# A change to a kernel

A Trainium2 kernel in raw Bass. Each change is traced through the code before it is run; then its result is given, and at the end why.

## The inputs

From the reference program:

~~~python
D_MODEL = 1024
BATCH = 1
SEQ = 256
DEPTH = 1
DIFF_HEADS = D_MODEL // 256
DIFF_QK_DIM = 64
DIFF_V_DIM = 2 * DIFF_QK_DIM
DIFF_WIDTH = DIFF_HEADS * DIFF_V_DIM
MOBA_HEADS = D_MODEL // 128
MOBA_HEAD_DIM = 64
MOBA_WIDTH = MOBA_HEADS * MOBA_HEAD_DIM
MOBA_BLOCK = 256
MOBA_TOPK = 3
MIX_WIDTH = DIFF_WIDTH + MOBA_WIDTH
Q_BLOCK = 128
DIFF_QK_COLS = DIFF_HEADS * 2 * DIFF_QK_DIM
IN_COLS = 2 * DIFF_QK_COLS + DIFF_WIDTH + 3 * MOBA_WIDTH
REL_BUCKETS = 32
REL_MAX_DIST = 128
N_BIAS_COLS = 2 * DIFF_HEADS + MOBA_HEADS
PEER_HEADS = 8
PEER_NKEYS = 128
PEER_N_EXPERTS = PEER_NKEYS * PEER_NKEYS
PEER_KEY_DIM = 128
PEER_TOPK = 16
PEER_CHUNK = 128
NORM_EPS = 1e-6
NEG_INF = -1e30
kernel_name = 'hymba_diffattn_moba_peer_block'
_drawn_inputs = setup_inputs
def setup_inputs(seed: int = 0) -> dict:
    key = jax.random.key(seed)
    ks = jax.random.split(key, 18)
    D = D_MODEL
    f32 = jnp.float32
    nrm = lambda k, shape, s: jax.random.normal(k, shape, f32) * s
    return {
        'x': nrm(ks[0], (BATCH, SEQ, D), 1.0),
        'c': nrm(ks[1], (BATCH, D), 1.0),
        'rel_bias': nrm(ks[2], (REL_BUCKETS, N_BIAS_COLS), 0.5),
        'w_ada': nrm(ks[3], (DEPTH, D, 6 * D), D ** -0.5),
        'b_ada': nrm(ks[4], (DEPTH, 6 * D), 0.02),
        'norm1_g': 1.0 + nrm(ks[5], (DEPTH, D), 0.05),
        'w_in': nrm(ks[6], (DEPTH, D, IN_COLS), D ** -0.5),
        'diff_lambda': nrm(ks[7], (DEPTH, 4, DIFF_QK_DIM), 0.1),
        'diff_subln_g': 1.0 + nrm(ks[8], (DEPTH, DIFF_V_DIM), 0.05),
        'w_out': nrm(ks[9], (DEPTH, MIX_WIDTH, D), MIX_WIDTH ** -0.5),
        'norm2_g': 1.0 + nrm(ks[10], (DEPTH, D), 0.05),
        'peer_wq': nrm(ks[11], (DEPTH, D, PEER_HEADS * 2 * PEER_KEY_DIM), D ** -0.5),
        'peer_keys': nrm(ks[12], (DEPTH, PEER_HEADS, 2, PEER_NKEYS, PEER_KEY_DIM), PEER_KEY_DIM ** -0.5),
        'peer_u': nrm(ks[13], (DEPTH, PEER_N_EXPERTS, D), D ** -0.5),
        'peer_v': nrm(ks[14], (DEPTH, PEER_N_EXPERTS, D), PEER_HEADS ** -0.5),
        'final_g': 1.0 + nrm(ks[15], (D,), 0.05),
    }
def setup_inputs(seed=0):
    import zlib
    import numpy as np
    out = dict(_drawn_inputs(seed))
    spreads = {}
    factors = {}
    for name, (base, spread) in spreads.items():
        noise = np.random.default_rng([zlib.crc32(name.encode()), seed]).standard_normal(out[name].shape)
        drawn = base * np.exp(spread * noise) if base else spread * noise
        out[name] = __import__('jax').numpy.asarray(drawn.astype(out[name].dtype))
    for name, factor in factors.items():
        out[name] = (out[name] * factor).astype(out[name].dtype)
    return out
~~~

## The kernel

This version passes the check below. Parts that the changes do not touch are left out, as marked.

~~~python
from contextlib import ExitStack
import concourse.bass as bass
from concourse import mybir
P = 128
D = 1024
SEQ = 256
DC = D // P
TT = SEQ // P
DIFF_HEADS = 4
MOBA_HEADS = 8
DH = 64
GW = 256
# ... lines 13 to 21 left out
BLOCKS = 128
STREAM = 2 * BLOCKS
RAW = 5
HI = 3
WS = 3
WHOLE = 6
HALVED = (7, 8)
SPLIT = {"win0": 3, "win1a": 6}
LATE = 11
LAST = 4
EXP_AT = 38
POOL_LOW = 46
# ... lines 34 to 39 stand in the diff
NG = SEQ // GT
GP = 2
GATE_SCALE = 2.0 ** 14
EPS = 1e-6
MASKED = -1e30
LAMBDA_INIT = 0.8 - 0.6
QK_SCALE = DH ** -0.5
TABLE = P - 1 + SEQ
LOG_BUCKETS = [16, 19, 21, 24, 27, 31, 35, 40, 46, 52, 59, 67, 77, 87, 99, 113]
PIECE = DC * D
ALU = mybir.AluOpType
ACT = mybir.ActivationFunctionType
# ... lines 52 to 60 left out
def hybrid_peer_layer(nc, x, c_col, c_row, rel_t, w_mod, w_gate, cols, b_row, lam, final_g,
                      w_in, w_out, wq, keys_t, u_t, v_b, out):
    base = (nc.sbuf_base + 31) // 32 * 32
    with ExitStack() as ctx:
        ctx.enter_context(nc.sbuf_tensor("arena", [P, 52900], F32))
        def at(name, word, shape, dt=F32):
            return nc.alloc_sbuf_tensor_at(name, shape, dt, offset=base + 4 * word)
        def sem(name):
            return ctx.enter_context(nc.semaphore(name))
        R = [0, PIECE, 2 * PIECE, 3 * PIECE, 4 * PIECE]
        RAW0, X0, M0, G20, S0 = 40960, 45056, 47104, 51200, 52224
        act = at("act", 0, [P, BLOCKS, SEQ])
# ... lines 73 to 79 left out
        place = {"win0": R[4], "win1a": R[1] + 4096, "win1b": R[0], "win2": R[2], "wo": R[4], "wq0": R[2], "wq1": R[0]}
        wide_of = {n: D // 2 if n in ("win1a", "win1b") else D for n in place}
        full = {n: at(n, w, [P, DC, wide_of[n]]) for n, w in place.items()}
        low_of = {n: at(n + "_low", place[n], [P, DC, wide_of[n]], F32R) for n in ("win0", "win1a", "win1b", "win2", "wo", "wq0", "wq1")}
        first_high = {"win0": [at(f"win0_high{n}", R[3] + 1024 + 2048 * n, [P, D], F32R) for n in range(2)],
                      "win1a": [at(f"win1a_high{n}", R[3] + 6144 + 512 * n, [P, D // 2], F32R) for n in range(2)]}
        step_high = [at(f"step_high{n}", w, [P, DC, GW], F32R) for n, w in enumerate((R[3] + 4096, R[4]))]
        high_of = [at(f"high{n}", w, [P, DC, GW], F32R) for n, w in enumerate((R[3], R[3] + 2048, M0))]
        hh = at("hh", R[1], [P, 2, DC, SEQ], F32R)
        logit = at("logit", R[1] + 4096, [P, 2, 2, SEQ])
        prob = at("prob", R[1] + 5120, [P, 2, 2, SEQ])
        probT = at("probT", R[1] + 6144, [P, 2, 4, P])
        g1b = at("g1b", R[1] + 7168, [P, D])
        qk = at("qk", R[3], [P, 2 * PAIRS, SEQ])
# ... lines 94 to 98 left out
        qT = at("qT", R[3] + 4096, [P, LISTS, SEQ])
# ... lines 100 to 114 left out
        end_split = at("end_split", 9216, [P, 2, SEQ], F32R)
        peer = at("peer", 4096, [P, TT, D])
        hi_t = at("hi", R[4], [P, HI, D], F32R)
        h2r = at("h2r", R[4] + 4096, [P, 2, DC, SEQ], F32R)
        corr = at("corr", R[4] + 2048, [P, 2, 2, SEQ])
# ... lines 120 to 129 left out
        hT = at("hT", RAW0 + 2048, [P, DC, SEQ])
        xs = at("xs", X0, [P, TT, D])
        bias = at("bias", M0, [P, MAPS, SEQ])
        diff_out = at("diff_out", M0, [P, TT, 512])
        head_junk = at("head_junk", M0 + 1024, [P, TT * DIFF_HEADS, P])
        keys = at("keys", M0 + 2048, [P, LISTS, KEYS])
        wsplit = at("wsplit", M0, [P, WS, 2, SEQ], F32R)
        gelu_out = at("gelu_out", M0 + 1024, [P, 2, SEQ])
        iota_t = at("iota_t", M0, [P, GQ, KEYS, PT], F16)
        oh2 = at("oh2", M0 + 256, [P, 2, GQ, KEYS, PT], F16)
        keys_h = at("keys_h", M0 + 768, [P, 2, SEQ], F16)
        chosenT = at("chosenT", M0 + 1536, [P, 3, SEQ])
# ... lines 142 to 147 stand in the diff
        ones = at("ones", S0 + 256, [P, P])
        small = [S0 + 384]
        def sm(name, shape):
            n = 1
            for s in shape[1:]:
                n *= s
            t = at(name, small[0], shape)
            small[0] += (n + 7) // 8 * 8
            return t
        ccol = sm("ccol", [P, DC])
        cact = sm("cact", [P, DC])
        small_cols = sm("small_cols", [P, 6 * DC + 1])
# ... lines 160 to 174 left out
        rsum = sm("rsum", [P, UNITS, 2])
        eps_col = sq[:, 3, 0:1]
        rlam = sm("rlam", [P, TT * DIFF_HEADS])
        hsq = sm("hsq", [P, TT * DIFF_HEADS])
        hrs = sm("hrs", [P, TT * DIFF_HEADS])
        assert small[0] <= S0 + 676
        banks = ctx.enter_context(nc.psum_tensor("banks", [P, 8, 512], F32))
        bank = [banks[:, n, :] for n in range(8)]
        scratch = nc.dram_tensor("bias_table", [MAPS, TABLE], F32, kind="Internal")
        c_in, small_in, lam_sem, rel_in, g1row_in, g2row_in, fin_in = map(
            sem, ("c_in", "small_in", "lam_sem", "rel_in", "g1row_in", "g2row_in", "fin_in"))
        x_in = [sem(f"x_in{t}") for t in range(TT)]
# ... lines 187 to 193 stand in the diff
        table_built, table_out, out_done = map(sem, ("table_built", "table_out", "out_done"))
        bias_in = [sem(f"bias_in{n}") for n in range(2)]
        const_ready, ones_ready, pool_step = map(sem, ("const_ready", "ones_ready", "pool_step"))
        cact_ready, squared, rooted, lam_exp, lam_ready = map(
            sem, ("cact_ready", "squared", "rooted", "lam_exp", "lam_ready"))
        v_step = sem("v_step")
        ada_step, sc2_read, sh2_read = map(sem, ("ada_step", "sc2_read", "sh2_read"))
        line_ready, line_spread = map(sem, ("line_ready", "line_spread"))
        crow_in, crow_ready, sc1_ready, sh1_ready, mod_ready = map(
            sem, ("crow_in", "crow_ready", "sc1_ready", "sh1_ready", "mod_ready"))
        var_ready, acc_ready, rows_ready, rows_read = map(sem, ("var_ready", "acc_ready", "rows_ready", "rows_read"))
        row_high = {n: sem(f"{n}_row_high") for n in ("win0", "win1a")}
        row_low = {n: sem(f"{n}_row_low") for n in ("win0", "win1a")}
        hh_high, hh_low, step_ready, step_low = map(sem, ("hh_high", "hh_low", "step_ready", "step_low"))
        chunk_done = sem("chunk_done")
        rstd_ready, xn_ready = map(sem, ("rstd_ready", "xn_ready"))
        xT_ready, hT_ready, proj_out = map(sem, ("xT_ready", "hT_ready", "proj_out"))
        group_high, group_low, out_low, query_low, group_done = map(
            sem, ("group_high", "group_low", "out_low", "query_low", "group_done"))
        scores_ready, logits_ready, max_ready, exp_done, attn_ready = map(
            sem, ("scores_ready", "logits_ready", "max_ready", "exp_done", "attn_ready"))
        pT_ready, pT_out, pv_done, pv_out, head_sq, nat_ready = map(
            sem, ("pT_ready", "pT_out", "pv_done", "pv_out", "head_sq", "nat_ready"))
        mixT_ready, mix_high, mix_split, x1_ready = map(sem, ("mixT_ready", "mix_high", "mix_split", "x1_ready"))
        first_rows_done, second_left, second_right = map(sem, ("first_rows_done", "second_left", "second_right"))
        x2T_ready, h2T_even, h2T_odd, h2_high, h2_split = map(
            sem, ("x2T_ready", "h2T_even", "h2T_odd", "h2_high", "h2_split"))
        q_out, q_corr, q_sum, s_ready, s_out = map(sem, ("q_out", "q_corr", "q_sum", "s_ready", "s_out"))
        gate_max, gate_exp, chosen_ready, cT_ready, cT_out = map(
# ... lines 223 to 228 stand in the diff
            sem, ("wh_ready", "wl_ready", "peer_ready", "x2_ready", "final_ready", "weighed", "right_ready"))
        block = ctx.enter_context(nc.Block())
        GROUPS = [(n, col) for n in ("win0", "win1a", "win1b", "win2", "wo", "wq0", "wq1")
                  for col in range(0, wide_of[n], GW)]
        N_IN, N_OUT = 12, 4
        WO, WQ = N_IN, N_IN + N_OUT
        GIVES = [(kind, n * (GW if kind == "v" else 2)) for n in range(4) for kind in "qkv"]
        STEPS = [(g, e, quarter) for g in range(WHOLE, N_IN) for e in range(2) for quarter in range(4)]
        FIRST = 4
        FILL = [4] * LATE
        assert FIRST + sum(FILL) == len(STEPS) and len(FILL) == LATE
        def steps_at(a):
# ... lines 241 to 246 stand in the diff
            return a // 8, a // 2 % TT, a // 4 % 2 * 2 + a % 2
        def score_banks(a):
            return (4, 5) if a % 2 else (0, 1)
        def pT_bank(a):
            return 3 if a == UNITS - 2 else 2
        def whole_bank(g):
            return (0, 1, 2, 5, 6, 7)[g]
        def x_place(c):
            return 3 + c // 2 % 2, c % 2 * SEQ
        def high_at(n):
            return end_high[:, :] if n == STREAM - 1 else hi_t[:, n % HI, :]
        def split_at(j):
            return end_split[:, :, :] if j == BLOCKS - 1 else wsplit[:, j % WS]
# ... lines 260 to 263 left out
        def gated_before(n):
            return GT * min(max(n - GATE_AT, 0), NG)
        def g_bank(g):
            return (6, 7, 2, 3)[g % 4]
        def place_pairs(c):
            return c // 2, c % 2 * SEQ
# ... lines 270 to 272 left out
        def _(sp):
            def load(name, dst, src):
                sp.dma_start(dst[:, :, :], src).then_inc(loaded[name], 16)
# ... lines 276 to 282 left out
            def load_win(c):
                sp.dma_start(full["win0"][:, c, :], w_in[0][:, c, :]).then_inc(win0_in[c], 16)
                sp.dma_start(full["win1a"][:, c, :], w_in[1][:, c, 0:D // 2]).then_inc(win1a_in[c], 16)
            def load_bias(kind):
                m = kind * UNITS // 2
                sp.dma_start(bias[:, m:m + MAPS // 2, :],
                             bass.AP(tensor=scratch, offset=m * TABLE, ap=[[1, P], [TABLE, MAPS // 2], [1, SEQ]])
# ... lines 290 to 330 left out
            for n in range(STREAM):
                if n >= RAW:
                    sp.wait_ge(block_used, n - RAW + 1)
                sp.dma_start(raw[n % RAW][:, :], u_t[n] if n < BLOCKS else v_b[n - BLOCKS]
                             ).then_inc(raw_full[n % RAW], 16)
            sp.wait_ge(wl_ready, BLOCKS)
            sp.wait_ge(wh_ready, BLOCKS)
# ... lines 338 to 349 left out
        def _(pool):
# ... lines 351 to 361 left out
            for n, lo in enumerate(LOG_BUCKETS):
                hi = (LOG_BUCKETS + [SEQ])[n + 1]
# ... lines 364 to 383 left out
        def _(sc):
# ... lines 385 to 395 left out
            nc.scalar.activation(crow[:, 0:512], bank[0], ACT.Copy).then_inc(crow_ready, 1)
# ... lines 397 to 400 left out
            for half in range(2):
                cols = slice(half * 512, (half + 1) * 512)
                for t in range(TT):
                    last = nc.scalar.activation(nat[:, t, cols], xs[:, t, cols], ACT.Copy, scale=rstd[:, 0, t:t + 1])
                last.then_inc(xn_ready, 1)
            def high_group(w):
# ... lines 407 to 409 left out
                nc.scalar.activation(high_slot(w)[:, :, :], full[name][:, :, col:col + GW], ACT.Copy
                                     ).then_inc(group_high, 1)
            def high_columns(dst, a, b, nth, place, src_ready, even, odd, done):
# ... lines 413 to 416 left out
                nc.scalar.activation(hT[:, c, :], bank[n][:, col:col + SEQ], ACT.Identity, scale=a[:, 0, c:c + 1],
# ... lines 418 to 420 left out
                nc.scalar.activation(dst[:, 0, c:c + 2, :], hT[:, c:c + 2, :], ACT.Copy).then_inc(done, 1)
            def proj_copy(g):
# ... lines 423 to 425 left out
                if kind == "v":
# ... lines 427 to 429 left out
                    nc.scalar.activation(v[:, :, n:n + GW], src.rearrange("p (t n) -> p t n", t=TT), ACT.Copy
                                         ).then_inc(proj_out, 1)
                else:
                    n += PAIRS if kind == "k" else 0
                    nc.scalar.activation(qk[:, n:n + 2, :].rearrange("p a s -> p (a s)"), src, ACT.Copy,
                                         scale=QK_SCALE if kind == "q" else 1.0).then_inc(proj_out, 1)
            def step_part(n):
# ... lines 437 to 439 left out
                nc.scalar.activation(step_high[n][:, :, :], full[name][:, :, col:col + GW], ACT.Copy
# ... lines 441 to 450 left out
            def pT_copy(a):
# ... lines 452 to 456 left out
                nc.scalar.activation(probT[:, a % 2, 0:n, :].rearrange("p n q -> p (n q)"),
                                     bank[pT_bank(a)][:, 0:n * P], ACT.Copy).then_inc(pT_out, 1)
            def mix_high_part(b):
                sc.wait_ge(mixT_ready, 2 * b + 2)
                nc.scalar.activation(hh[:, 0, 2 * b:2 * b + 2, :], bank[b].rearrange("p (c s) -> p c s", c=2),
                                     ACT.Copy, scale=sub08[:, 0:1] if 2 * b < DIFF_HEADS else 1.0).then_inc(mix_high, 1)
            for c in range(DC):
                n, col = x_place(c)
                sc.wait_ge(mod_ready, c + 1)
                sc.wait_ge(xT_ready, c // 2 * 2 + 2)
                nc.scalar.activation(hT[:, c, :], bank[n][:, col:col + SEQ], ACT.Identity, scale=a1[:, 0, c:c + 1],
                                     bias=a1[:, 1, c:c + 1]).then_inc(hT_ready, 1)
                sc.wait_ge(hT_ready, c + 1)
                nc.scalar.activation(hh[:, 0, c, :], hT[:, c, :], ACT.Copy).then_inc(hh_high, 1)
                for name, landed in (("win0", win0_in), ("win1a", win1a_in)):
# ... lines 472 to 478 stand in the diff
            nc.scalar.activation(lexp[:, :], lsum[:, :], ACT.Exp).then_inc(lam_exp, 1)
            for g in range(WHOLE):
                proj_copy(g)
            exps(0)
            step_part(0)
            for a in range(UNITS):
                if a == 1:
                    step_part(1)
                if a + 1 < UNITS:
                    exps(a + 1)
                for g in done_at(a) if a < LATE else []:
                    proj_copy(g)
# ... lines 491 to 493 left out
                if a == 8:
                    sc.wait_ge(pv_done, 8)
                    nc.scalar.activation(diff_out[:, :, :], banks[:, 6:8, :], ACT.Copy).then_inc(pv_out, 1)
# ... lines 497 to 524 left out
            nc.scalar.activation(nat[:, 0, :], xs[:, 0, :], ACT.Copy, scale=rstd[:, 1, 0:1]).then_inc(xn_ready, 1)
# ... lines 526 to 528 left out
            nc.scalar.activation(nat[:, 1, D // 2:D], xs[:, 1, D // 2:D], ACT.Copy, scale=rstd[:, 1, 1:2]
                                 ).then_inc(second_right, 1)
            for b in range(DC // 2):
                high_columns(h2r, a2, b, DC + 1, place_h2, x2T_ready, h2T_even, h2T_odd, h2_high)
            high_group(WQ + 2)
            for g in range(LISTS // 2):
                sc.wait_ge(group_done, WQ + g + 1)
                if g < 2:
                    nc.scalar.activation(qT[:, 2 * g:2 * g + 2, :].rearrange("p a s -> p (a s)"), bank[4 + g],
                                         ACT.Copy).then_inc(q_out, 1)
                else:
# ... lines 540 to 542 left out
                    nc.scalar.activation(corr[:, g % 2, :, :], banks[:, b:b + 2, SEQ:2 * SEQ], ACT.Copy
# ... lines 544 to 546 left out
            warm_table(0, ACT.Gelu)
            def high(n):
                sc.wait_ge(raw_full[n % RAW], 16 * (n // RAW + 1))
                if n == HI - 1:
                    sc.wait_ge(q_sum, LISTS // 2 - 2)
                if n == STREAM - 1:
                    sc.wait_ge(block_used, BLOCKS + 48)
                elif n >= HI:
                    sc.wait_ge(block_used, n - HI + 1)
                nc.scalar.activation(high_at(n), raw[n % RAW][:, :], ACT.Copy).then_inc(high_ready, 1)
            for g in range(TT * LISTS // 4):
                t, l = g % 2, 4 * (g // 2)
                sc.wait_ge(s_ready, g + 1)
                nc.scalar.activation(score[:, t, l:l + 4, :].rearrange("p l n -> p (l n)"), bank[s_bank(g)],
                                     ACT.Copy).then_inc(s_out, 1)
                if g in (3, 5, 7):
# ... lines 563 to 568 stand in the diff
                if before:
                    if n >= GATE_AT + 3:
                        sc.wait_ge(late_act, n - GATE_AT - 2)
                    last = nc.scalar.activation(gelu_out[:, n % 2, 0:before], bank[4 + n % 2][:, 0:before], ACT.Gelu)
# ... lines 573 to 578 stand in the diff
                nc.scalar.activation(act[:, n:BLOCKS, g * GT:(g + 1) * GT],
                                     bank[g_bank(g)].rearrange("p (k j) -> p j k", k=GT)[:, n:BLOCKS, :],
                                     ACT.Copy).then_inc(gates_out, 1)
            def whigh(j):
                if j == 0:
                    sc.wait_ge(gates_out, NG)
                if j == 2:
                    sc.wait_ge(late_act, BLOCKS - 1 - GATE_AT)
                if j >= WS and j < BLOCKS - 1:
# ... lines 588 to 593 stand in the diff
                    gelu(n - 1)
                if 0 <= n - 2 - GATE_AT < NG:
                    keep_gates(n - 2 - GATE_AT)
                if n == EXP_AT:
                    for t in range(TT):
                        sc.wait_ge(gate_max, t + 1)
                        nc.scalar.activation(gate[:, t, :, :], gate[:, t, :, :], ACT.Exp).then_inc(gate_exp, 1)
                if n + 1 >= BLOCKS and n + 1 < STREAM:
                    whigh(n + 1 - BLOCKS)
            warm_table(1, ACT.Sqrt)
            sc.wait_ge(x2_ready, 1)
            nc.scalar.activation(end_junk[:, 0, :], xs[:, 0, :], ACT.Square, scale=D ** -0.5,
# ... lines 606 to 618 left out
            nc.scalar.activation(xs[:, 1, D // 2:D], peer[:, 1, D // 2:D], ACT.Copy, scale=rstd[:, 2, 1:2]
                                 ).then_inc(right_ready, 1)
        @block.tensor
        def _(pe):
            def to_columns(src, done, chunks, place, scaled=False):
                for c in chunks:
                    for t in range(TT):
                        b, col = place(c)
                        dst, here = bank[b][:, col + t * P:col + (t + 1) * P], src[:, t, c * P:(c + 1) * P]
                        if scaled:
                            last = nc.tensor.matmul(dst, here, diag[:, t, :], start=True, stop=True)
                        else:
                            last = nc.tensor.transpose(dst, here, ident[:, :])
                    last.then_inc(done, 1)
            def mod_row(src, half, dst):
                return nc.tensor.matmul(dst, ones[:, :], src[:, half * 512:half * 512 + 512], start=True, stop=True)
            def query_high(w, dst, e, chunks, first, parts=(0, 1)):
                high, out = high_slot(w), dst[:, e * 256:(e + 1) * 256]
                for c in chunks:
                    for part in parts:
                        nc.tensor.matmul(out, high[:, c, e * P:(e + 1) * P], h2r[:, part, c, :],
                                         start=(first and c == 0 and part == 0), stop=False, skip_group_check=True)
            def query_lows(w, dst):
                name, col = GROUPS[w]
                low = low_of[name]
                for e in range(2):
                    pe.wait_ge(query_low, 2 * (w - WQ) + 1 + e)
                    for c in range(DC):
                        last = nc.tensor.matmul(dst[:, e * 256:(e + 1) * 256], low[:, c, col + e * P:col + (e + 1) * P],
                                                h2r[:, 0, c, :], start=False, stop=(c == DC - 1), skip_group_check=True)
                last.then_inc(group_done, 1)
            def query_wide(w, g):
                high, (name, col) = high_slot(w), GROUPS[w]
                pe.wait_ge(group_high, w - WO + 1)
                for e in range(2):
                    both = bank[query_banks(g) + e].rearrange("p (k s) -> p k s", k=2)
                    for c in range(DC):
                        nc.tensor.matmul(both, high[:, c, e * P:(e + 1) * P], h2r[:, :, c, :], start=(c == 0), stop=False,
                                         skip_group_check=True)
                for e in range(2):
                    pe.wait_ge(group_low, 2 * (g - 2) + 1 + e)
                    for c in range(DC):
                        last = nc.tensor.matmul(bank[query_banks(g) + e][:, 0:SEQ],
                                                low_of[name][:, c, col + e * P:col + (e + 1) * P], h2r[:, 0, c, :],
                                                start=False, stop=(c == DC - 1), skip_group_check=True)
# ... lines 664 to 666 left out
            def out_high(g, e, chunks):
                high = high_slot(WO + g)
                out, here = out_place(g, e), slice(e * P, (e + 1) * P)
                for c in chunks:
                    for part in range(2):
                        nc.tensor.matmul(out, hh[:, part, c, here], high[:, c, :],
                                         start=((e == 0 or g == N_OUT - 1) and c == 0 and part == 0), stop=False,
                                         skip_group_check=True)
# ... lines 675 to 678 left out
            def out_low_half(g, e):
# ... lines 680 to 682 left out
                for c in range(DC):
                    last = nc.tensor.matmul(out, hh[:, 0, c, here], low[:, c, col:col + GW],
                                            start=False, stop=(c == DC - 1), skip_group_check=True)
# ... lines 686 to 696 left out
            def plain(g, e, chunks, dst, first, final):
                name, col = GROUPS[g]
                out = dst[:, e * 256:(e + 1) * 256]
                for c in chunks:
                    if GIVES[g][0] == "v":
                        last = nc.tensor.matmul(out, hT[:, c, e * P:(e + 1) * P], full[name][:, c, col:col + GW],
                                                start=(first and c == 0 and e == 0), stop=(c == DC - 1),
                                                skip_group_check=True)
                    else:
                        last = nc.tensor.matmul(out, full[name][:, c, col + e * P:col + (e + 1) * P], hT[:, c, :],
                                                start=(first and c == 0 and e == 0), stop=(c == DC - 1),
                                                skip_group_check=True)
# ... lines 709 to 711 left out
            def halved_step(g, e, quarter):
# ... lines 713 to 723 left out
                for c in chunks:
                    for part in range(2):
                        if tokens:
                            nc.tensor.matmul(out, hh[:, part, c, part_of], high[:, c, :],
                                             start=(e == 0 and c == 0 and part == 0), stop=False, skip_group_check=True)
                        else:
                            nc.tensor.matmul(out, high[:, c, part_of], hh[:, part, c, :],
                                             start=(e == 0 and c == 0 and part == 0), stop=False, skip_group_check=True)
                if quarter == 0:
                    pe.wait_ge(step_low, 2 * n + (2 if tokens else e + 1))
                for c in chunks:
                    if tokens:
                        last = nc.tensor.matmul(out, hh[:, 0, c, part_of], low[:, c, col:col + GW],
                                                start=False, stop=(c == DC - 1), skip_group_check=True)
                    else:
                        last = nc.tensor.matmul(out, low[:, c, col + e * P:col + (e + 1) * P], hh[:, 0, c, :],
                                                start=False, stop=(c == DC - 1), skip_group_check=True)
# ... lines 741 to 750 left out
            def in_halves(g, e, c):
# ... lines 752 to 756 left out
                if GIVES[g][0] == "v":
                    here = slice(e * P, (e + 1) * P)
                    for part in range(2):
                        nc.tensor.matmul(out, hh[:, part, c, here], high[:, col:col + GW], start=False, stop=False,
                                         skip_group_check=True)
                    pe.wait_ge(row_low[name], c - SPLIT[name] + 1)
                    last = nc.tensor.matmul(out, hh[:, 0, c, here], low[:, col:col + GW], start=False, stop=(c == DC - 1),
                                            skip_group_check=True)
                else:
                    for part in range(2):
                        nc.tensor.matmul(out, high[:, cols], hh[:, part, c, :], start=False, stop=False,
                                         skip_group_check=True)
                    pe.wait_ge(row_low[name], c - SPLIT[name] + 1)
                    last = nc.tensor.matmul(out, low[:, cols], hh[:, 0, c, :], start=False, stop=(c == DC - 1),
                                            skip_group_check=True)
                if e == 1 and c == DC - 1:
                    last.then_inc(group_done, 1)
                return last
            def whole_chunk(c):
                pe.wait_ge(hT_ready, c + 1)
                order = (4, 5, 0, 1, 2, 3) if SPLIT["win0"] <= c < SPLIT["win1a"] else range(WHOLE)
                for g in order:
# ... lines 779 to 785 stand in the diff
                        pe.wait_ge(hh_high, c + 1)
                        pe.wait_ge(hh_low, c - SPLIT["win0"] + 1)
                        for e in range(2):
                            last = in_halves(g, e, c)
                if c < DC - 1:
                    last.then_inc(chunk_done, 1)
            pe.wait_ge(ones_ready, 1)
            pe.wait_ge(line_ready, 1)
            for half in range(2):
                nc.tensor.matmul(bank[half], ones[0:1, :], c_line[0:1, half * 512:half * 512 + 512], start=True, stop=True
                                 ).then_inc(line_spread, 1)
            pe.wait_ge(const_ready, 2)
            pe.wait_ge(xn_ready, 1)
# ... lines 799 to 941 left out
                    last = nc.tensor.matmul(bank[s_bank(g)][:, e * P:(e + 1) * P], qT[:, l, t * P:(t + 1) * P],
                                            keys[:, l, :], start=True, stop=True)
                last.then_inc(s_ready, 1)
            def low_ready(n):
                if n in SORT_LOW:
                    pe.wait_ge(vector_low, SORT_LOW.index(n) + 1)
                elif n < POOL_LOW:
                    pe.wait_ge(pool_low, n + 1 - len([k for k in SORT_LOW if k < n]))
                else:
                    pe.wait_ge(vector_low, len(SORT_LOW) + n - POOL_LOW + 1)
            def u_block(n):
                pe.wait_ge(high_ready, n + 1)
# ... lines 954 to 967 stand in the diff
                if g >= 4:
                    pe.wait_ge(gates_out, g - 3)
                for k in range(GT):
                    for e in range(GP):
                        last = nc.tensor.matmul(bank[g_bank(g)][:, k * KEYS:(k + 1) * KEYS], oh1[:, g % 2, k // PT, :, k % PT],
                                                oh2g[:, g % 2, e, k // PT, :, k % PT], start=(e == 0), stop=(e == GP - 1))
                last.then_inc(gates_ready, 1)
            def v_high(j, t):
                n = BLOCKS + j
                for e in range(2):
                    for half in range(2):
                        nc.tensor.matmul(bank[2 * t + half][:, :], split_at(j)[:, e, t * P:(t + 1) * P],
                                         high_at(n)[:, half * 512:half * 512 + 512],
                                         start=(j == 0 and e == 0), stop=False, skip_group_check=True)
            def v_low(j, t):
                n = BLOCKS + j
                for half in range(2):
                    last = nc.tensor.matmul(bank[2 * t + half][:, :], split_at(j)[:, 0, t * P:(t + 1) * P],
                                            lo_t[n % RAW][:, half * 512:half * 512 + 512],
                                            start=False, stop=(j == BLOCKS - 1), skip_group_check=True)
                return last
            def v_ready(j):
                pe.wait_ge(high_ready, BLOCKS + j + 1)
                pe.wait_ge(wh_ready, j + 1)
                pe.wait_ge(wl_ready, j + 1)
            def v_block(j):
# ... lines 994 to 996 left out
                low_ready(BLOCKS + j)
                for t in range(TT):
                    last = v_low(j, t)
                last.then_inc(block_used, 1)
            def v_part(j, t, half):
                n = BLOCKS + j
                cols = slice(half * 512, (half + 1) * 512)
                for e in range(2):
                    nc.tensor.matmul(bank[2 * t + half][:, :], split_at(j)[:, e, t * P:(t + 1) * P],
                                     high_at(n)[:, cols], start=False, stop=False, skip_group_check=True)
                return nc.tensor.matmul(bank[2 * t + half][:, :], split_at(j)[:, 0, t * P:(t + 1) * P],
                                        lo_t[n % RAW][:, cols], start=False, stop=(j == BLOCKS - 1),
                                        skip_group_check=True)
            pe.wait_ge(s_out, 6)
            for n in range(BLOCKS):
# ... lines 1012 to 1018 left out
                if 0 <= n - GATE_AT < NG:
                    gates(n - GATE_AT)
# ... lines 1021 to 1023 left out
            for j in range(BLOCKS - LAST):
                v_block(j)
            for j in range(BLOCKS - LAST, BLOCKS):
                v_ready(j)
                low_ready(BLOCKS + j)
# ... lines 1029 to 1031 left out
            for half in range(2):
                for j in range(BLOCKS - LAST, BLOCKS):
# ... lines 1034 to 1036 left out
        def _(ve):
# ... lines 1038 to 1043 left out
            def add_chunk(dst, w, c, done=None):
                if c == 0:
                    ins = nc.vector.tensor_scalar(dst[:, :], w, cact[:, 0:1], None, ALU.mult)
                else:
                    ve.wait_ge(ada_step, ada_steps[0])
                    ins = nc.vector.scalar_tensor_tensor(out=dst[:, :], in0=w, scalar=cact[:, c:c + 1],
                                                         in1=dst[:, :], op0=ALU.mult, op1=ALU.add)
# ... lines 1051 to 1055 left out
            def mod_chunk(w, a, kind, col, c):
                return nc.vector.tensor_tensor_reduce(out=w[:, c, :], in0=w[:, c, :], in1=crow[:, :], scale=1.0,
                                                      scalar=bcol[:, col, c:c + 1], op0=ALU.mult, op1=ALU.add,
                                                      accum_out=a[:, kind, c:c + 1])
            def gate_sum(dst, name, w, chunks):
                for c in chunks:
                    if name == "g2":
                        if c == 0:
                            ve.wait_ge(loaded[name], 16)
                        add_chunk(dst, w[:, c, :], c, acc_ready)
                    else:
                        if c % (DC // 2) == 0:
                            ve.wait_ge(loaded[name + "ab"[c // (DC // 2)]], 16)
                        add_chunk(dst, w[c // (DC // 2)][:, c % (DC // 2), :], c, acc_ready)
            def mod2(name, w, kind, chunks, done):
                for c in chunks:
                    if c == 0 or (name == "sc2" and c == DC // 2):
                        ve.wait_ge(loaded[name + "ab"[c // (DC // 2)]], 16)
                    nc.vector.tensor_tensor_reduce(out=w[c // (DC // 2)][:, c % (DC // 2), :],
                                                   in0=w[c // (DC // 2)][:, c % (DC // 2), :], in1=crow[:, :], scale=1.0,
                                                   scalar=bcol[:, kind + 2, c:c + 1], op0=ALU.mult, op1=ALU.add,
                                                   accum_out=a2[:, kind, c:c + 1]).then_inc(done, 1)
            def modulate(a, n, c):
                nc.vector.scalar_tensor_tensor(out=a[:, 0, c], in0=a[:, 0, c], scalar=1.0, in1=gain[:, n, c],
                                               op0=ALU.add, op1=ALU.mult).then_inc(mod_ready, 1)
            def odd_chunk(a, b, nth, place, src_ready, odd):
# ... lines 1082 to 1085 left out
                nc.vector.tensor_scalar(hT[:, c, :], bank[n][:, col:col + SEQ], a[:, 0, c:c + 1], a[:, 1, c:c + 1],
                                        ALU.mult, ALU.add).then_inc(odd, 1)
            def rest(dst, b, high, done):
                two = slice(2 * b, 2 * b + 2)
                ve.wait_ge(high, b + 1)
                nc.vector.tensor_tensor(dst[:, 1, two, :], hT[:, two, :], dst[:, 0, two, :].bitcast(F32),
# ... lines 1092 to 1095 left out
            link(nc.vector.tensor_tensor_reduce(out=nat[:, 1, :], in0=xs[:, 1, :], in1=xs[:, 1, :], scale=1.0,
                                                scalar=0.0, op0=ALU.mult, op1=ALU.add, accum_out=sq[:, 0, 1:2]))
            ve.wait_ge(squared, 1)
            nc.vector.tensor_scalar(sq[:, 0, :], sq[:, 0, :], 1.0 / D, EPS, ALU.mult, ALU.add
# ... lines 1100 to 1116 left out
            def halves(c):
                for name in ("win0", "win1a"):
# ... lines 1119 to 1127 left out
            for c in range(2, DC):
                mod_columns(c)
                if c > SPLIT["win0"]:
# ... lines 1131 to 1134 left out
            for c in range(SPLIT["win0"]):
# ... lines 1136 to 1145 left out
            for n in range(2):
                nc.vector.tensor_tensor_reduce(out=lam_t[:, n, :], in0=lam_in[:, 2 * n * DH:(2 * n + 1) * DH],
                                               in1=lam_in[:, (2 * n + 1) * DH:(2 * n + 2) * DH], scale=1.0,
                                               scalar=0.0, op0=ALU.mult, op1=ALU.add,
                                               accum_out=lsum[:, n:n + 1]).then_inc(lam_ready, 1)
            ve.wait_ge(lam_exp, 1)
            link(nc.vector.scalar_tensor_tensor(out=neglam[:, :], in0=lexp[:, 1:2], scalar=-LAMBDA_INIT,
                                                in1=lexp[:, 0:1], op0=ALU.add, op1=ALU.subtract))
            nc.vector.tensor_scalar(sub08[:, :], sub, 1.0 - LAMBDA_INIT, None, ALU.mult)
            def logits(a):
# ... lines 1156 to 1164 left out
                nc.vector.tensor_tensor(logit[:, a % 2, :, 0:nk], banks[:, b0:b0 + 2, 0:nk],
                                        bias[:, m0:m0 + 2, 0:nk][:, :, ::-1], ALU.add).then_inc(logits_ready, 1)
# ... lines 1167 to 1169 left out
            def combine(a):
# ... lines 1171 to 1177 left out
                nc.vector.scalar_tensor_tensor(out=prob[:, a % 2, 0, 0:nk], in0=prob[:, a % 2, 0, 0:nk],
                                               scalar=rsum[:, a, 0:1], in1=prob[:, a % 2, 1, 0:nk],
                                               op0=ALU.mult, op1=ALU.add).then_inc(attn_ready, 1)
# ... lines 1181 to 1190 left out
            for a in range(UNITS):
# ... lines 1192 to 1199 left out
                if a == 10:
                    ve.wait_ge(head_sq, TT * DIFF_HEADS)
                    nc.vector.tensor_scalar(hsq[:, :], hsq[:, :], 1.0 / P, EPS, ALU.mult, ALU.add
                                            ).then_inc(var_ready, 1)
                if a in (LATE, LATE + 1):
# ... lines 1205 to 1208 left out
                    nc.vector.tensor_tensor(g1b[:, cols], bank[3], g1b[:, cols], ALU.add).then_inc(rows_read, 1)
# ... lines 1210 to 1250 left out
            def residual(g):
# ... lines 1252 to 1255 left out
                nc.vector.tensor_tensor(xs[:, :, cols], xs[:, :, cols], nat[:, :, cols], ALU.add
# ... lines 1257 to 1267 left out
            def last_residual(t):
# ... lines 1269 to 1275 left out
                nc.vector.tensor_tensor(xs[:, t, cols], xs[:, t, cols], nat[:, t, cols], ALU.add).then_inc(x1_ready, 1)
                ve.wait_ge(x1_ready, N_OUT + t)
                ve.wait_ge(squared, 1 + TT)
                nc.vector.tensor_tensor_reduce(out=nat[:, t, cols], in0=xs[:, t, cols], in1=xs[:, t, cols],
                                               scale=1.0 / D, scalar=sq_cols[:, t, 0:1], op0=ALU.mult, op1=ALU.add,
# ... lines 1281 to 1294 left out
            for b in range(DC // 2):
# ... lines 1296 to 1299 left out
                if b:
                    rest(h2r, b - 1, h2_high, h2_split)
            rest(h2r, DC // 2 - 1, h2_high, h2_split)
# ... lines 1303 to 1305 left out
            def query_sum(g):
                b = query_banks(g)
                ve.wait_ge(q_corr, g - 1)
                nc.vector.tensor_tensor(qT[:, 2 * g:2 * g + 2, :], banks[:, b:b + 2, 0:SEQ], corr[:, g % 2, :, :],
                                        ALU.add).then_inc(q_sum, 1)
# ... lines 1311 to 1318 left out
            link(nc.vector.tensor_tensor(g2b[:, :], banks[:, 0:2, :].rearrange("p b n -> p (b n)"), g2b[:, :], ALU.add))
# ... lines 1320 to 1337 left out
            for t in range(TT):
# ... lines 1339 to 1345 left out
                link(nc.vector.tensor_tensor(cand[:, :, :, :], spread(halves_v[:, 0], 3, TOPK),
                                             spread(halves_v[:, 1], 2, TOPK), ALU.add))
# ... lines 1348 to 1357 left out
                for half in range(2):
# ... lines 1359 to 1363 left out
                    link(nc.vector.tensor_reduce(chosen[:, t, half, :], hit[:, :, :, :], AX.X, ALU.add))
# ... lines 1365 to 1367 left out
            link(nc.vector.tensor_reduce(gsum[:, :, :], gate[:, :, :, :], AX.X, ALU.add))
# ... lines 1369 to 1386 left out
                last.then_inc(onehot_ready, 1)
            def gate_acts(g):
                n = GATE_AT + g + 1
                ve.wait_ge(gates_ready, g + 1)
                ve.wait_ge(act_out, n)
                src = bank[g_bank(g)].rearrange("p (k j) -> p j k", k=GT)
                toks = slice(g * GT, (g + 1) * GT)
                nc.vector.tensor_tensor(act[:, 0:n, toks], src[:, 0:n, :], act[:, 0:n, toks], ALU.mult
                                        ).then_inc(gates_used, 1)
            def late(n):
                before = gated_before(n)
                ve.wait_ge(act_out, n + 1)
# ... lines 1399 to 1404 stand in the diff
                                        ALU.subtract).then_inc(wl_ready, 1)
            low(POOL_LOW)
            low(POOL_LOW + 1)
            link(nc.vector.tensor_copy(iota_t[:, :, :, :], spread(spread(iota[:, :], 1, GQ), 3, PT)))
            for t in range(TT):
                ve.wait_ge(cT_ready, t + 1)
                nc.vector.tensor_copy(chosenT[:, :, t * P:(t + 1) * P],
                                      bank[6 + t][:, 0:3 * P].rearrange("p (k q) -> p k q", k=3)
                                      ).then_inc(cT_out, 1)
            ve.wait_ge(cT_out, TT)
            nc.vector.tensor_copy(keys_h[:, :, :], chosenT[:, 0:2, :])
            link(nc.vector.tensor_copy(part_h[:, 0, :], chosenT[:, 2, :]))
            link(nc.vector.tensor_tensor(part_h[:, 1, :], chosenT[:, 2, :], part_h[:, 0, :], ALU.subtract))
            for n in range(POOL_LOW, STREAM):
                if n == GATE_AT - 2:
# ... lines 1420 to 1425 stand in the diff
                    gate_acts(n - 1 - GATE_AT)
                if n + 2 < STREAM:
                    low(n + 2)
                if n + 2 == BLOCKS + 1:
                    ve.wait_ge(late_act, BLOCKS - 2 - GATE_AT)
                    wlow(0)
                if n == BLOCKS:
                    ve.wait_ge(late_act, BLOCKS - 1 - GATE_AT)
                if n + 2 > BLOCKS and n + 2 < STREAM:
                    wlow(n + 2 - BLOCKS)
            ve.wait_ge(wl_ready, BLOCKS)
            def end_residual(t, cols, nth):
# ... lines 1438 to 1440 left out
                nc.vector.tensor_tensor(xs[:, t, cols], xs[:, t, cols], peer[:, t, cols], ALU.add).then_inc(x2_ready, 1)
# ... lines 1442 to 1452 left out
            nc.vector.tensor_scalar(sq[:, 2, 1:2], sq_cols[:, 1, 0:1], EPS, None, ALU.add).then_inc(var_ready, 1)
# ... lines 1454 to 1463 left out
def kernel(x, c, rel_bias, w_ada, b_ada, norm1_g, w_in, diff_lambda, diff_subln_g,
# ... lines 1465 to 1479 left out
    rows = {
# ... lines 1481 to 1495 left out
        "u_t": np.ascontiguousarray(np.asarray(peer_u)[0].reshape(P, BLOCKS, DC, P).transpose(1, 3, 2, 0)
                                    ).reshape(BLOCKS, P, D),
        "v_b": np.ascontiguousarray(np.asarray(peer_v)[0].reshape(P, BLOCKS, D).transpose(1, 0, 2)),
# ... lines 1499 to 1501 left out
    out = nc.dram_tensor("out", (SEQ, D), F32, kind="ExternalOutput").ap()
    hybrid_peer_layer(nc, out=out, **aps)
    r = run_bass_kernel_spmd(nc, [{f"in_{k}": a for k, a in rows.items()}], core_ids=[0])
    return r.results[0]["out"].reshape(1, SEQ, D)
~~~

## The check

Each version is built for the chip and then run in the instruction-level simulator with its race detector on. The run must end, and the outputs must be finite and agree with the reference within bounds. A version can fail by a data race, a semaphore race, a deadlock, NaN or inf, wrong values, a read of memory that it has not written, or a refusal by the build. The simulator fills memory that was never written with NaN and refuses most reads of bytes that still belong to an earlier tile. The race detector takes semaphore waits and drains, with what follows from them, as order. Queue order serves between TensorE's matmuls and transposes, except in the row-tile case below; on another engine it does not order a compute instruction's write after an earlier compute instruction's read, whatever the distance. It also counts as data races, when nothing orders them, two engines on one PSUM bank and 32-partition quadrant, reads included; two matmuls from different row tiles of one tiling mode into one bank and quadrant; and two Pool instructions in which different Q7 cores both read or both write the same 16 partitions, the cores being counted from each operand's start partition. A wait on an engine's compute instruction covers its earlier compute instructions. Most reads of SBUF or PSUM bytes last written under another tensor's name are refused, padding included.

## Change 1, to the kernel above

~~~diff
--- before.py
+++ after.py
@@ -34,6 +34,7 @@
 SORT_LOW = (15, 19, 24, 42)
 TURN_AT = 47
 GATE_AT = 53
+WIDE_FROM = 118
 GT = 4
 PT = 2
 GQ = GT // PT
@@ -142,6 +143,8 @@
         part_h = at("part_h", M0 + 2304, [P, GP, SEQ], F16)
         oh1 = at("oh1", M0 + 2560, [P, 2, GQ, KEYS, PT], F16)
         oh2g = at("oh2g", M0 + 3072, [P, 2, GP, GQ, KEYS, PT], F16)
+        u_part = at("u_part", M0 + 2560, [P, 2, SEQ])
+        u_sum = at("u_sum", M0 + 3072, [P, 2, SEQ])
         g2b = at("g2b", G20, [P, D])
         ident = at("ident", S0, [P, P])
         iota = at("iota", S0 + 128, [P, P])
@@ -187,7 +190,7 @@
         shift_in = [sem(f"shift_in{c}") for c in range(DC)]
         scale_in = [sem(f"scale_in{c}") for c in range(DC)]
         win0_in = [sem(f"win0_in{c}") for c in range(DC)]
-        win1a_in = [sem(f"win1a_in{c}") for c in range(DC)]
+        win1a_in = [sem(f"win1a_in{c}") if c in (0, 5, 6, 7) else win0_in[c] for c in range(DC)]
         names = ("win1b", "win2", "g1a", "g1b", "sc2a", "sc2b", "sh2a", "wo", "wq0", "g2", "wq1", "keys")
         loaded = {n: sem(f"loaded_{n}") for n in names}
         raw_full = [sem(f"raw_full{n}") for n in range(RAW)]
@@ -223,6 +226,7 @@
             sem, ("gate_max", "gate_exp", "chosen_ready", "cT_ready", "cT_out"))
         high_ready, pool_low, vector_low, block_used, act_out, late_act = map(
             sem, ("high_ready", "pool_low", "vector_low", "block_used", "act_out", "late_act"))
+        part_out, summed = map(sem, ("part_out", "summed"))
         second_ready, onehot_ready, gates_ready, gates_used, gates_out = map(
             sem, ("second_ready", "onehot_ready", "gates_ready", "gates_used", "gates_out"))
         wh_ready, wl_ready, peer_ready, x2_ready, final_ready, weighed, right_ready = map(
@@ -241,6 +245,8 @@
             return STEPS[FIRST + sum(FILL[:a]):FIRST + sum(FILL[:a + 1])]
         def done_at(a):
             return [g for g, e, quarter in steps_at(a) if (e, quarter) == (1, 3)]
+        def win_count(c):
+            return 16 if c in (0, 5, 6, 7) else 32
         def high_slot(w):
             return high_of[(w - WO) % 3]
         def unit(a):
@@ -472,7 +478,7 @@
                     if c >= SPLIT[name]:
                         if c >= SPLIT[name] + 2:
                             sc.wait_ge(chunk_done, c - 1)
-                        sc.wait_ge(landed[c], 16)
+                        sc.wait_ge(landed[c], win_count(c))
                         nc.scalar.activation(first_high[name][c % 2][:, :], full[name][:, c, :], ACT.Copy
                                              ).then_inc(row_high[name], 1)
             sc.wait_ge(lam_ready, 2)
@@ -563,6 +569,11 @@
                     high((g - 3) // 2)
             def gelu(n):
                 before = gated_before(n)
+                if n >= WIDE_FROM:
+                    sc.wait_ge(late_act, n - GATE_AT - 2)
+                    sc.wait_ge(summed, n - WIDE_FROM + 1)
+                    nc.scalar.activation(gelu_out[:, n % 2, :], u_sum[:, n % 2, :], ACT.Gelu).then_inc(act_out, 1)
+                    return
                 sc.wait_ge(block_used, n + 1)
                 if n == GATE_AT:
                     sc.wait_ge(cT_out, TT)
@@ -573,6 +584,11 @@
                 if before < SEQ:
                     last = nc.scalar.activation(act[:, n, before:SEQ], bank[4 + n % 2][:, before:SEQ], ACT.Gelu)
                 last.then_inc(act_out, 1)
+            def copy_part(n):
+                sc.wait_ge(block_used, n + 1)
+                if n >= WIDE_FROM + 2:
+                    sc.wait_ge(summed, n - WIDE_FROM - 1)
+                nc.scalar.activation(u_part[:, n % 2, :], bank[4 + n % 2][:, SEQ:2 * SEQ], ACT.Copy).then_inc(part_out, 1)
             def keep_gates(g):
                 n = GATE_AT + g + 1
                 sc.wait_ge(gates_used, g + 1)
@@ -588,6 +604,8 @@
                     sc.wait_ge(block_used, BLOCKS + j - WS + 1)
                 nc.scalar.activation(split_at(j)[:, 0, :], act[:, j, :], ACT.Copy).then_inc(wh_ready, 1)
             for n in range(1, STREAM):
+                if WIDE_FROM <= n - 1 < BLOCKS:
+                    copy_part(n - 1)
                 if HI <= n + 1 < STREAM:
                     high(n + 1)
                 if n <= BLOCKS:
@@ -779,7 +797,7 @@
                     name = GROUPS[g][0]
                     if c < SPLIT[name]:
                         if g in (0, 4):
-                            pe.wait_ge((win0_in if name == "win0" else win1a_in)[c], 16)
+                            pe.wait_ge((win0_in if name == "win0" else win1a_in)[c], win_count(c))
                         for e in range(2):
                             last = plain(g, e, [c], bank[whole_bank(g)], True, e == 1 and c == DC - 1)
                     else:
@@ -954,14 +972,18 @@
                 if n >= 2:
                     pe.wait_ge(act_out, n - 1)
                 dst = bank[4 + n % 2][:, 0:SEQ]
+                both = bank[4 + n % 2].rearrange("p (k s) -> p k s", k=2)
                 for c in range(DC):
                     w = hi_t[:, n % HI, c * P:(c + 1) * P]
-                    nc.tensor.matmul(dst, w, h2r[:, 0, c, :], start=(c == 0), stop=False)
-                    nc.tensor.matmul(dst, w, h2r[:, 1, c, :], start=False, stop=False)
+                    if n >= WIDE_FROM:
+                        nc.tensor.matmul(both, w, h2r[:, :, c, :], start=(c == 0), stop=False, skip_group_check=True)
+                    else:
+                        nc.tensor.matmul(dst, w, h2r[:, 0, c, :], start=(c == 0), stop=False)
+                        nc.tensor.matmul(dst, w, h2r[:, 1, c, :], start=False, stop=False)
                 low_ready(n)
                 for c in range(DC):
                     last = nc.tensor.matmul(dst, lo_t[n % RAW][:, c * P:(c + 1) * P], h2r[:, 0, c, :],
-                                            start=False, stop=(c == DC - 1))
+                                            start=False, stop=(c == DC - 1), skip_group_check=(n >= WIDE_FROM))
                 last.then_inc(block_used, 1)
             def gates(g):
                 pe.wait_ge(onehot_ready, g + 1)
@@ -1399,6 +1421,12 @@
                 ve.wait_ge(gates_out, min(n - GATE_AT, NG))
                 nc.vector.tensor_tensor(act[:, n, 0:before], gelu_out[:, n % 2, 0:before], act[:, n, 0:before], ALU.mult
                                         ).then_inc(late_act, 1)
+            def add_parts(n):
+                ve.wait_ge(part_out, n - WIDE_FROM + 1)
+                if n >= WIDE_FROM + 2:
+                    ve.wait_ge(act_out, n - 1)
+                nc.vector.tensor_tensor(u_sum[:, n % 2, :], bank[4 + n % 2][:, 0:SEQ], u_part[:, n % 2, :], ALU.add
+                                        ).then_inc(summed, 1)
             def wlow(j):
                 ve.wait_ge(wh_ready, j + 1)
                 nc.vector.tensor_tensor(split_at(j)[:, 1, :], act[:, j, :], split_at(j)[:, 0, :].bitcast(F32),
@@ -1420,6 +1448,8 @@
                     onehots(0)
                 if 0 < n + 1 - GATE_AT < NG:
                     onehots(n + 1 - GATE_AT)
+                if WIDE_FROM <= n - 1 < BLOCKS:
+                    add_parts(n - 1)
                 if GATE_AT < n - 1 < BLOCKS:
                     late(n - 1)
                 if 0 <= n - 1 - GATE_AT < NG:
~~~

### Trace

1. Hunks in order.
- `WIDE_FROM = 118` is added.
- `u_part` (M0+2560) and `u_sum` (M0+3072), each [P, 2, SEQ] F32, are new names.
- `win1a_in[c]` becomes `win0_in[c]` for c = 1..4.
- `part_out` and `summed` are new semaphores.
- `win_count(c)` gives 16 for c in (0, 5, 6, 7), else 32. It is used in the ScalarE row split and in PE `whole_chunk`.
- `gelu(n)` from 118 reads `u_sum` and writes all of `gelu_out[:, n%2]`.
- `copy_part` (ScalarE) copies columns 256..511 of bank 4+n%2 to `u_part`. It is called first in ScalarE trip n+1.
- `u_block` from 118 issues one 512-column matmul per chunk. The low matmuls get `skip_group_check`.
- `add_parts` (VectorE) adds columns 0..255 and `u_part` into `u_sum`, and is called before `late`.

2. Shared load semaphores. For c = 1..4 the two DMAs of `load_win(c)` each add 16 to one semaphore. Could a wait pass with only part of the data? At 16 it could, since two DMAs in flight fill one count together; the Trainium skill's DMA page warns of this. The waits are:
- PE at c = 1, 2: g = 0 and g = 4 both want 32.
- PE at c = 3, 4: win0 is split, g = 4 wants 32.
- ScalarE at c = 3, 4 (win0): 32.
- c = 5: ScalarE win0 wants 16 and PE g = 4 wants 16, on separate semaphores.
- c = 6, 7: both names are split, on separate semaphores, 16 each.
- c = 0: separate, 16.

32 is the total of both DMAs, so only full landing meets it. The VectorE `halves` body is left out; the printed waits agree.

3. Could waiting for both loads hang? `load_win` issues the two back to back with no wait between them, so the second follows the first. Semaphore count: four fewer, two more.

4. Space. `oh1` is 2·2·128·2 = 1024 F16 = 512 words, M0+2560..3071. `u_part` is 512 words at the same place. `oh2g` is 2048 F16 = 1024 words, M0+3072..4095; `u_sum` takes 3072..3583. `part_h` ends at 2560 and `g2b` starts at M0+4096. `wsplit` ends at M0+1536. No live neighbour is hit.

5. Are the one-hots dead when `u_part` is first written? NG = 256/4 = 64. PE runs `gates(63)` in trip n = 116. `copy_part(118)` waits `block_used` >= 119, incremented by the last matmul of `u_block(118)`, which PE issues after `gates(63)`; matmuls complete in order, so the reads of `oh1` and `oh2g` are over. VectorE's last `onehots(63)` is in its trip 115 and is ordered through `onehot_ready`, PE and `block_used`. `add_parts(118)` waits `part_out` >= 1, which carries the same chain to `u_sum`. Each new name is written before it is read: `part_out` covers `u_part`, `summed` covers `u_sum`.

6. Wide matmul. `both` is [P, 2, 256], 512 fp32, one bank; moving `h2r[:, :, c, :]` is 512 columns, the shape `query_wide` uses. At c = 0 `start=True` clears bits for the whole bank and overwrites both halves. For c = 1..7 both halves accumulate. The low products add into columns 0..255 only, without start. Hence left = w·h_high + low·h_high and right = w·h_low; their sum is the old value up to fp32 rounding. Stale contents of the right half never enter.

7. Does the right half lacking a stop matter? `query_wide` leaves its right half unstopped, and `corr` reads it. Here too `skip_group_check=True` is on every matmul from 118. For n <= 117 the flag is False and each group closes itself with stop.

8. Bank conflicts on bank 4 for n = 118:
- PE writes after `act_out` >= 117, that is `gelu(116)`.
- ScalarE reads columns 256..511 after `block_used` >= 119.
- VectorE reads columns 0..255 after `part_out` >= 1, so after the ScalarE read.
- `gelu(118)` waits `summed` >= 1, then raises `act_out` to 119.
- `u_block(120)` waits `act_out` >= 119, so both readers are done.

Bank 5 at n = 119 gives the same with 118, 120, 2 and 2. `gates` uses 6, 7, 2, 3, and the v phase uses 0..3.

9. Slot reuse. `copy_part(120)` waits `summed` >= 1: `add_parts(118)` has read slot 0. `add_parts(120)` waits `act_out` >= 119: `gelu(118)` has read `u_sum` slot 0. `gelu(n)` waits `late_act` >= n-55; `late(m)` leaves m-53, so this is `late(n-2)`. For n = 118 it is 63, after `late(116)`. First two trips of each have no earlier reader under the new names; the one-hots are step 5's.

10. Is the gated range right? `gated_before(118)` = 4·min(65, 64) = 256, so writing all of `gelu_out` matches `late`'s 0:256. n = 117 also has 256 and keeps the old path.

11. Deadlock at entry. ScalarE trip 119: `copy_part(118)` needs `u_block(118)`, which needs `high(118)` (trip 117), `gelu(116)` (trip 117) and `low(118)` (VectorE trip 116). All are earlier. Then `high(120)` and `gelu(118)`, which needs `add_parts(118)` in VectorE trip 119, ahead of `late(118)`. No cycle.

12. Middle: VectorE trip 119 ends with `low(121)`, which may need `high(121)` of ScalarE trip 120. In front of it stands `copy_part(119)`, wanting `block_used` 120. `u_block(119)` needs `high(119)` (ScalarE 118), `low(119)` (VectorE 117) and `act_out` 118. Those are done, and `high` stands before `gelu(119)`, which needs VectorE trip 120. It opens.

13. End: VectorE 127 does `add_parts(126)`, `late(126)` (`late_act` 73), `low(129)`, then the wait for 73 and `wlow(0)`. `high(129)` is in ScalarE 128 behind `copy_part(127)`, needing `u_block(127)`: `act_out` 126, `high(127)`, `low(127)` from VectorE 125. `whigh(0)` in ScalarE 127 follows `gelu(126)`, whose `summed` 9 comes at the start of VectorE 127. VectorE 128 then does `add_parts(127)`, needing `part_out` 10, and `late(127)`, giving 74. `whigh(2)` waits for 74 before overwriting `gelu_out`. All reachable.

14. Legality: `add_parts` has one PSUM and one SBUF input and fp32 SBUF output. The ScalarE copy and the Gelu are fp32 with SBUF outputs. Both helpers are defined before their loops, and the counts have one incrementing engine each.

15. Weighing. No printed line shows a fault. The riskiest new access is VectorE reading bank 4+n%2 while PE could refill it; `sc.wait_ge(summed, n - WIDE_FROM + 1)` ahead of the `act_out` increment closes it. What remains is an unseen wait on a shared load semaphore. The forecast is that the version passes.

Verdict before the run: it passes the check (chance of passing: 90 in 100).

### Result

The version deadlocked.

~~~text
DeadlockException: Deadlock detected!
simulate(): machine quiescent with 8 timeline(s) still parked — deadlock:
  Core 0: ACT waits for DVE, DVE waits for ACT.
  Core 0: ACT is stuck at I-2185 (Activation, kernel.py:575): summed (Sem241) is 9 and must be >= 10. DVE I-11998 (TensorTensor, kernel.py:1428) would add 1, but comes 2 instructions after I-11995, where DVE is stuck.
  Core 0: DVE is stuck at I-11995 (TensorTensor, kernel.py:1432): wh_ready (Sem247) is 1 and must be >= 2. ACT I-2186 (Activation, kernel.py:605) would add 1, but comes 1 instruction after I-2185, where ACT is stuck; 126 more instructions would add to it.
  Core 0: SP is stuck at I-504 (DMACopy, kernel.py:340): block_used (Sem237) is 129 and must be >= 130. PE I-8222 (Matmult, kernel.py:1007) would add 1, but comes 12 instructions after I-8209, where PE is stuck; 122 more instructions would add to it.
  Core 0: PL is stuck at I-12549 (EventSemaphore, just after kernel.py:387): barrier_Pool_Activation_PE_DVE_SP_gather (Sem96) is 0 and must be >= 4. ACT I-12540 (Drain, just after kernel.py:637) would add 1, but comes 391 instructions after I-2185, where ACT is stuck; 3 more instructions would add to it.
  Core 0: PE is stuck at I-8209 (EventSemaphore, just before kernel.py:1001): wh_ready (Sem247) is 1 and must be >= 2. ACT I-2186 (Activation, kernel.py:605) would add 1, but comes 1 instruction after I-2185, where ACT is stuck; 126 more instructions would add to it.
~~~

## Trying a fix

ACT waits for `summed` >= 10, which is `gelu(127)` in ScalarE trip 128 (127 - 118 + 1 = 10). DVE waits for `wh_ready` >= 2, which is `wlow(1)`. VectorE trip 127 calls `wlow(0)` and then, since 127 + 2 > `BLOCKS`, also `wlow(1)`; the trace counted only the first. `whigh(1)` ends ScalarE trip 128, behind `gelu(127)`, whose tenth `summed` comes from `add_parts(127)` in VectorE trip 128, behind `wlow(1)`. The new `sc.wait_ge(summed, n - WIDE_FROM + 1)` closes this cycle; PE and SP only queue behind it. With ScalarE's order and waits kept, `add_parts(127)` must stand before `wlow(1)`. Moving that call keeps ScalarE's order and every wait. The earlier trips call no `wlow`.

~~~diff
--- before.py
+++ after.py
@@ -1449,5 +1449,5 @@
                 if 0 < n + 1 - GATE_AT < NG:
                     onehots(n + 1 - GATE_AT)
-                if WIDE_FROM <= n - 1 < BLOCKS:
+                if WIDE_FROM <= n - 1 < BLOCKS - 1:
                     add_parts(n - 1)
                 if GATE_AT < n - 1 < BLOCKS:
@@ -1460,4 +1460,5 @@
                     ve.wait_ge(late_act, BLOCKS - 2 - GATE_AT)
                     wlow(0)
+                    add_parts(BLOCKS - 1)
                 if n == BLOCKS:
                     ve.wait_ge(late_act, BLOCKS - 1 - GATE_AT)
~~~

`add_parts(127)` now needs `part_out` 10 from `copy_part(127)`, which stands behind `whigh(0)` but ahead of `gelu(127)`, and `act_out` 126, already given. `gelu(127)` and `whigh(1)` then run, so `wlow(1)` opens, and `late(127)` raises `late_act` to 74 for `whigh(2)`. Ten `summed` increments remain, in order, and no buffer moves. The residual risk is a left-out line in the closing phase that meets `u_part` or `u_sum`; that seems small. Chance of passing: 92 in 100.

The patched version passed the check.

The run confirms that moving `add_parts(127)` ahead of `wlow(1)` opens the cycle and that no second fault stood behind it; the patched version was not run on a chip. Both hunks work together and were not tested apart. The patch cures the fault and gives up nothing of the change: `wlow(1)` already had to follow `gelu(127)` through `whigh(1)`. By the printed lines, issuing `whigh(1)` ahead of `gelu(127)` in ScalarE would also open this cycle; that was not run.

## Why change 1 failed

The rule comes from the code: each engine's stream stops at its wait, so a call placed later in that stream cannot release it. In the passing kernel `gelu(127)` waited for `block_used` 128 and `late_act` 72, both reached without VectorE trip 128. The Trainium skill's page on debugging hangs lists an unsatisfiable set of waits as a cause, so a chip would hang too (not run).

The trace in hindsight. Step 13 went wrong. It ran VectorE trip 127 as "`add_parts(126)`, `late(126)` (`late_act` 73), `low(129)`, then the wait for 73 and `wlow(0)`" and ended "All reachable". It took `wlow(0)` for the last call of that trip and passed over the printed line `if n + 2 > BLOCKS and n + 2 < STREAM:`, which holds there too.

The step also listed `whigh(0)` and `whigh(2)` but never placed `whigh(1)`. Listing the producer of `wh_ready` 2 beside the producer of `summed` 10 would have closed the cycle on the page.

Step 15's "No printed line shows a fault" and its pointer to an unseen load wait fall with it. Steps 11 and 12 recount correctly, but their orders hold only before the handover. The counts in steps 5, 8, 9 and 10 also stand.

To carry over. When a change makes one engine's step wait on a new instruction of another engine inside software-pipelined loops, write out every call of both engines in the last trips, where the next phase's lookahead starts, and place the producer of each wait.
